# A change to a kernel

A Trainium2 kernel in raw Bass. Each change is traced through the code before it is run; then its result is given, and at the end why.

## The inputs

From the reference program:

~~~python
D_MODEL = 2048
BATCH = 1
SEQ = 256
DEPTH = 1
DEC_BATCH = 8
DEC_SEQ = 8
PAST_LEN = 256
PAGE_SIZE = 128
HEAD_DIM = 128
NSA_HEADS = 8
NSA_KV_HEADS = 2
NSA_GROUP = NSA_HEADS // NSA_KV_HEADS
CMP_LEN = 32
CMP_STRIDE = 16
SEL_BLOCK = 64
SEL_TOP_N = 16
WINDOW = 512
FORCE_BONUS = 1.0e4
MOBA_HEADS = 4
MOBA_BLOCK = 256
MOBA_TOP_K = 3
MEM_HEADS = 4
N_MEM = 256
NSA_Q_BLOCK = 64
MOBA_Q_BLOCK = 32
NSA_WIDTH = NSA_HEADS * HEAD_DIM
NSA_KV_WIDTH = NSA_KV_HEADS * HEAD_DIM
MOBA_WIDTH = MOBA_HEADS * HEAD_DIM
MEM_WIDTH = MEM_HEADS * HEAD_DIM
N_BRANCH = 3
IN_SPLITS = (NSA_WIDTH, 2 * NSA_KV_WIDTH, 2 * NSA_KV_WIDTH, 2 * NSA_KV_WIDTH, 3 * NSA_HEADS, NSA_WIDTH,
             MOBA_WIDTH, 2 * MOBA_WIDTH, MOBA_WIDTH, MEM_WIDTH, MEM_WIDTH, N_BRANCH * D_MODEL)
IN_WIDTH = sum(IN_SPLITS)
RMS_EPS = 1e-6
NEG_INF = -1e30
kernel_name = 'hybrid_nsa_moba_memory_step'
_drawn_inputs = setup_inputs
def setup_inputs(seed: int = 0) -> dict:
    key = jax.random.key(seed)
    ks = jax.random.split(key, 24)
    f32 = jnp.float32
    n_pages = PAST_LEN // PAGE_SIZE
    n_pool = (5 * DEC_BATCH * n_pages + 3) // 4
    win_rows = min(WINDOW, PAST_LEN)
    def nrm(k, shape, scale):
        return jax.random.normal(k, shape, f32) * scale
    page_table = jax.random.permutation(ks[0], n_pool)[:DEC_BATCH * n_pages].reshape(DEC_BATCH, n_pages).astype(jnp.int32)
    return {
        'x_prompt': nrm(ks[1], (BATCH, SEQ, D_MODEL), 1.0),
        'x_sample': nrm(ks[2], (DEC_BATCH, DEC_SEQ, D_MODEL), 1.0),
        'cache_cmp_kv': nrm(ks[3], (DEPTH, n_pool, PAGE_SIZE, 2, NSA_KV_HEADS, HEAD_DIM), 1.0),
        'cache_sel_kv': nrm(ks[4], (DEPTH, n_pool, PAGE_SIZE, 2, NSA_KV_HEADS, HEAD_DIM), 1.0),
        'cache_moba_kv': nrm(ks[5], (DEPTH, n_pool, PAGE_SIZE, 2, MOBA_HEADS, HEAD_DIM), 1.0),
        'cache_win_kv': nrm(ks[6], (DEPTH, DEC_BATCH, win_rows, 2, NSA_KV_HEADS, HEAD_DIM), 1.0),
        'cache_mem_kv': nrm(ks[7], (DEPTH, DEC_BATCH, N_MEM, 2, MEM_HEADS, HEAD_DIM), 1.0),
        'page_table': page_table,
        'mem_prompt': nrm(ks[8], (BATCH, N_MEM, D_MODEL), 1.0),
        'norm_g': 1.0 + nrm(ks[9], (DEPTH, D_MODEL), 0.1),
        'w_in': nrm(ks[10], (DEPTH, D_MODEL, IN_WIDTH), D_MODEL ** -0.5),
        'phi_pos': nrm(ks[11], (DEPTH, 2, CMP_LEN, HEAD_DIM), 0.1),
        'phi_w1': nrm(ks[12], (DEPTH, 2, CMP_LEN, HEAD_DIM, HEAD_DIM), (CMP_LEN * HEAD_DIM) ** -0.5),
        'phi_w2': nrm(ks[13], (DEPTH, 2, HEAD_DIM, HEAD_DIM), HEAD_DIM ** -0.5),
        'mem_norm_g': 1.0 + nrm(ks[14], (DEPTH, D_MODEL), 0.1),
        'w_mem_kv': nrm(ks[15], (DEPTH, D_MODEL, 2 * MEM_WIDTH), D_MODEL ** -0.5),
        'w_br_nsa': nrm(ks[16], (DEPTH, NSA_WIDTH, D_MODEL), NSA_WIDTH ** -0.5),
        'w_br_moba': nrm(ks[17], (DEPTH, MOBA_WIDTH, D_MODEL), MOBA_WIDTH ** -0.5),
        'w_br_mem': nrm(ks[18], (DEPTH, MEM_WIDTH, D_MODEL), MEM_WIDTH ** -0.5),
        'w_out': nrm(ks[19], (DEPTH, D_MODEL, D_MODEL), D_MODEL ** -0.5),
        'final_norm_g': 1.0 + nrm(ks[20], (D_MODEL,), 0.1),
    }
def setup_inputs(seed=0):
    import zlib
    import numpy as np
    out = dict(_drawn_inputs(seed))
    spreads = {}
    factors = {'phi_pos': 5.805}
    for name, (base, spread) in spreads.items():
        noise = np.random.default_rng([zlib.crc32(name.encode()), seed]).standard_normal(out[name].shape)
        drawn = base * np.exp(spread * noise) if base else spread * noise
        out[name] = jnp.asarray(drawn.astype(out[name].dtype))
    for name, factor in factors.items():
        out[name] = (out[name] * factor).astype(out[name].dtype)
    return out
~~~

## The kernel

This version passes the check below. Parts that the changes do not touch are left out, as marked.

~~~python
import numpy as np
import concourse.bass as bass
from concourse import mybir
from contextlib import ExitStack
P = 128
D_MODEL, SEQ, DEC_BATCH, DEC_SEQ, PAST, PAGE = 2048, 256, 8, 8, 256, 128
HD, NSA_H, GROUPS, MOBA_H, MEM_H, N_MEM = 128, 8, 2, 4, 4, 256
REP = NSA_H // GROUPS
CMP_LEN, CMP_STRIDE = 32, 16
N_CMP = SEQ // CMP_STRIDE - 1
EPS = 1e-6
NEG = -1e30
KB = D_MODEL // P
N_SMP = DEC_BATCH * DEC_SEQ
TOK = SEQ + N_SMP
HEADS = NSA_H + MOBA_H + MEM_H
PAGES = PAST // PAGE
KEYS_S = PAST + DEC_SEQ
SEQS = DEC_BATCH + 1
# ... lines 20 to 26 left out
HALF = TOK // 2
# ... lines 28 to 34 left out
AX = mybir.AxisListType.X
class Chain:
    def __init__(self, eng, sem):
        self.eng, self.sem, self.n, self.reg, self.per, self.at = eng, sem, 0, None, 0, 0
    def loop(self, reg, per):
        self.reg, self.per, self.at = reg, per, 0
# ... lines 41 to 43 left out
        self.reg, self.at = None, 0
    def add(self, ins):
        self.at += 1
        ins.then_inc(self.sem, 1)
        return self.n + self.at if self.reg is None else self.reg * self.per + (self.n + self.at)
    def wait(self, mark):
        self.eng.wait_ge(self.sem, mark)
    def link(self, ins):
        self.wait(self.add(ins))
    def settle(self):
        self.n, self.at = self.n + self.at, 0
def build(nc, A):
    ctx = ExitStack()
    with ctx:
        def sem(name):
            return ctx.enter_context(nc.semaphore(name))
# ... lines 60 to 63 left out
        def at(name, shape, dt, offset):
            size = 4 * int(np.prod(shape[1:]))
            assert offset % 32 == 0 and offset + size <= LIMIT - 64, (name, offset, size)
            return nc.alloc_sbuf_tensor_at(name, shape, dt, offset=offset)
# ... lines 68 to 76 left out
        ident = fixed("ident", [P, P])
        ones = fixed("ones", [P, P])
        gains = fixed("gains", [P, 3, KB])
        w_phi2 = fixed("w_phi2", [P, 2, P])
        dist = fixed("dist", [P, 2 * SEQ])
        mask_cmp = fixed("mask_cmp", [P, 2, CMP_STRIDE])
# ... lines 83 to 90 left out
        nmx = fixed("nmx", [P, 8])
        sums = fixed("sums", [P, 8])
        rsc = fixed("rsc", [P, 8])
        used_up = top[0]
        hid = fixed("hid", [P, 2, SEQS * GROUPS * N_CMP])
# ... lines 96 to 99 left out
        F = top[0]
        Z_, O_, Q_, K_, V_, G_ = F, F + 20480, F + 40960, F + 61440, F + 81920, F + 94208
# ... lines 102 to 127 left out
        o_t = at("o_t", [P, HEADS, TOK], f32, O_)
# ... lines 129 to 136 left out
        p_x = fixed("p_x", [P, 2, SEQ])
        assert top[0] <= K_ + 4 * 4 * TOK
        top[0] = G_ + 4608
        pt_ab = fixed("pt_ab", [P, 2, 512])
# ... lines 141 to 147 stand in the diff
        top[0] = K_ + 5632
        kt_nsa = fixed("kt_nsa", [P, 4, KEYS_S])
        kt_moba = fixed("kt_moba", [P, 4, KEYS_S])
        kt_mem = fixed("kt_mem", [P, 4, N_MEM])
# ... lines 152 to 155 left out
        vs_moba = fixed("vs_moba", [P, 2, 4 * P])
        vs_mem = fixed("vs_mem", [P, 2, 4 * P])
# ... lines 158 to 163 left out
        ptb_mem = fixed("ptb_mem", [P, 2, P])
        assert top[0] <= G_ + 4608
        top[0] = G_ + 4608
        vs_new = fixed("vs_new", [P, 8 * P])
        ptb_nsa = fixed("ptb_nsa", [P, 3, P])
        ptb_moba = fixed("ptb_moba", [P, 2, P])
# ... lines 170 to 184 left out
        bank = [ctx.enter_context(nc.psum_tensor(f"bank{n}", [P, 512], f32)) for n in range(8)]
        W, (S0, S1, S2, P0, P1, OB) = bank[:2], bank[2:]
# ... lines 187 to 189 left out
        def two(name):
            return [sem(f"{name}{u}") for u in range(2)]
        raw_ready, hi_ready, lo_ready, mm_done, w_free = [two(n) for n in ("raw_ready", "hi_ready", "lo_ready", "mm_done", "w_free")]
        v_out, g12_rdy = two("v_out"), two("g12_rdy")
        m_in, next_in = [[sem(f"{name}{n}") for n in range(4)] for name in ("m_in", "next_in")]
        x_in, first_in, second_in = [[sem(f"{name}{n}") for n in range(len(HEAD))] for name in ("x_in", "first_in", "second_in")]
        first_gd = [sem(f"first_gd{n}") for n in range(len(HEAD))]
        v_raw_in = [sem(f"v_raw_in{n}") for n in range(4)]
        v_hi_rdy, v_lo_rdy = sem("v_hi_rdy"), sem("v_lo_rdy")
        (gains_in, ones_rdy, second_hi, second_lo, next_hi, next_lo, x_squared, m_squared, x_summed, m_summed, ss_done, rms_v, rms_r, hi_x, lo_x, hi_m, lo_m, gn_in, gn_rdy, gn_done, gn_copied,
         consts_in, g_turned, g_tanh, g_rows, pages_in, cmp_in, cmp_in2, c_hi_rdy, c_lo_rdy, c_half, mem_back, pos_in, own_cmp, hid_x, hid_e, hid_rdy, kc_done,
         kc_rdy, im_v, im_r, im_rdy, v_turned, v_rows_rdy, kv_out, gate_wr, gate_rd, vnew_wr, win_wr) = [sem(n) for n in (
             "gains_in ones_rdy second_hi second_lo next_hi next_lo x_squared m_squared x_summed m_summed ss_done rms_v rms_r hi_x lo_x hi_m lo_m gn_in gn_rdy gn_done gn_copied "
             "consts_in g_turned g_tanh g_rows pages_in cmp_in cmp_in2 c_hi_rdy c_lo_rdy c_half mem_back pos_in own_cmp hid_x hid_e hid_rdy kc_done "
             "kc_rdy im_v im_r im_rdy v_turned v_rows_rdy kv_out gate_wr gate_rd vnew_wr win_wr").split()]
        (s_ready, vc_rdy, max_rdy, exp_done, p_ready, pt_ready, pt_copied, o_ready, o_copied, z_rdy, z_tanh, z_done, g0_rdy,
         smp_saved, pt_win_copied) = [sem(n) for n in ("s_ready vc_rdy max_rdy exp_done p_ready pt_ready pt_copied o_ready "
                                        "o_copied z_rdy z_tanh z_done g0_rdy smp_saved pt_win_copied").split()]
        (b_staged, kt_in, vs_in, bs_ready, vcs_ready, vcs_copied, vcs_wr, bmax_rdy, bexp_done, bp_ready, bpt_ready, bpt_copied, brow_ready,
         brow_copied, bo_ready, bo_copied, pad_zero, new_zero, pc_zero, pb_zero, bias_in) = [
            sem(n) for n in ("b_staged kt_in vs_in bs_ready vcs_ready vcs_copied vcs_wr bmax_rdy bexp_done bp_ready bpt_ready bpt_copied "
                             "brow_ready brow_copied bo_ready bo_copied pad_zero new_zero pc_zero pb_zero bias_in").split()]
        (oz_rdy, oz_hi_rdy, oz_lo_rdy, mrg_rdy, mrg_hi_rdy, mrg_lo_rdy, y_in, y_sums, y_half, y_put, y_pres, y_squared, y_ssd, y_v, y_r, y_turned, y_inv, y_gained, y_rdy, y_wr) = [
            sem(n) for n in ("oz_rdy oz_hi_rdy oz_lo_rdy mrg_rdy mrg_hi_rdy mrg_lo_rdy y_in y_sums y_half y_put y_pres y_squared y_ssd y_v y_r "
                             "y_turned y_inv y_gained y_rdy y_wr").split()]
        dve_chain = sem("dve_chain")
        carrier = sem("carrier")
        block = ctx.enter_context(nc.Block())
        def one(t, idx, n=TOK, first=0):
# ... lines 219 to 446 left out
        def _(act):
# ... lines 448 to 519 left out
            def turned_v(u, n, idx, m, new):
# ... lines 521 to 524 left out
                nc.scalar.activation(v_rows[:, :, bass.ds(idx * P, P)],
                                     tb[:, 0:256].rearrange("p (n d) -> p n d", n=2), ACT.Copy).then_inc(v_rows_rdy, 1)
# ... lines 527 to 536 left out
            for n in range(2):
                nc.scalar.activation(mem_rows[:, n, :], (S2, OB)[n][:], ACT.Copy, scale=st[:, 10 + n:11 + n]).then_inc(v_rows_rdy, 2)
# ... lines 539 to 545 left out
            def cmp_high(c, q0, q1, half=None):
                src, dst = raw_blocks(c, q0, q1, half), high_blocks(q0, q1, half)
                nc.scalar.activation(dst, src, ACT.Copy).then_inc(c_hi_rdy, 1)
# ... lines 549 to 552 left out
            act.wait_ge(cmp_in2, 16 * PAGES * 2 * (DEC_BATCH - FIRST_SEQS))
# ... lines 554 to 574 left out
            for n in range(4):
                act.wait_ge(v_raw_in[n], 16)
                nc.scalar.activation(w_hi[:, 1, 4 * n:4 * n + 4], raw[:, 1, 4 * n:4 * n + 4], ACT.Copy).then_inc(v_hi_rdy, 1)
            act.sem_inc(hi_ready[1], 1)
            act.wait_ge(vcs_ready, 1)
            nc.scalar.activation(vc_rows[0:DEC_BATCH * N_CMP].rearrange("p n e -> p (n e)"), S0[0:DEC_BATCH * N_CMP, 0:2 * P], ACT.Copy).then_inc(vcs_copied, 1)
            act.wait_ge(vcs_copied, 1)
            for n in range(2):
                act.dma_start(vc_dram[n * DEC_BATCH * N_CMP:(n + 1) * DEC_BATCH * N_CMP, :], vc_rows[0:DEC_BATCH * N_CMP, n, :]).then_inc(vcs_wr, 16)
# ... lines 584 to 588 left out
            def softmax_rows(p, n, bias):
                nc.scalar.activation(p, p, ACT.Exp, bias=bias, accum_out=sums[:, n:n + 1]).then_inc(exp_done, 1)
            with act.Fori(0, 3) as k:
                value_pair(k)
# ... lines 593 to 599 stand in the diff
                act.wait_ge(max_rdy, i * 4 + 3)
                softmax_rows(p_win[:, 0:128], 4, nmx[:, 4:5])
                softmax_rows(p_win[:, 128:384], 5, nmx[:, 5:6])
                act.wait_ge(max_rdy, i * 4 + 4)
                for q in range(2):
                    softmax_rows(cross_rows(i, q), 6 + q, nmx[:, 6 + q:7 + q])
            def sample_exps(b):
                act.wait_ge(bmax_rdy, b * 2 + 1)
                nc.scalar.activation(pb_past, pb_past, ACT.Exp, bias=nmx[:, 0:1], accum_out=sums[:, 0:1]).then_inc(bexp_done, 1)
# ... lines 609 to 611 left out
                nc.scalar.activation(pb_x, pb_x, ACT.Exp, bias=nmx[:, 2:3], accum_out=sums[:, 2:3]).then_inc(bexp_done, 1)
            def z_tanh_tile(u, i):
                split_hi(u, i + (J_Z + 1))
                act.wait_ge(z_rdy, i * 2 + u + 1)
                if i + u:
                    act.wait_ge(z_done, i * 2 + u)
                nc.scalar.activation(z_tmp[:], z_t[:, i * 2 + u, :], ACT.Tanh, scale=0.5).then_inc(z_tanh, 1)
            prompt_exps(0)
            value_pair(3)
            for u in range(2):
# ... lines 622 to 628 stand in the diff
                nc.scalar.activation(o_t[:, i + NSA_H, 0:SEQ], OB[:, SEQ:2 * SEQ], ACT.Copy).then_inc(o_copied, 1)
                if i + 1 < NSA_H:
                    prompt_exps(i + 1)
                else:
                    sample_exps(0)
                z_tanh_tile(1, i)
            def gate0_tile(u, b):
                split_hi(u, b + (J_G0 + 1))
                act.wait_ge(w_free[u], b + (J_G0 + 2))
                nc.scalar.activation(g0_t[:, b * 2 + u, :], g0_t[:, b * 2 + u, :], ACT.Tanh, scale=0.5).then_inc(g0_rdy, 1)
            for b in range(DEC_BATCH):
# ... lines 640 to 643 left out
                nc.scalar.activation(o_win[:], OB[:, 64:P], ACT.Copy).then_inc(bo_copied, 1)
                nc.scalar.activation(o_t[:, NSA_H:HEADS, SEQ + b * DEC_SEQ:SEQ + (b + 1) * DEC_SEQ].rearrange("p (q h) t -> p q h t", q=2),
                                     OB[:, P:2 * P].rearrange("p (h q t) -> p q h t", q=4, t=DEC_SEQ)[:, 0:2], ACT.Copy).then_inc(bo_copied, 1)
                gate0_tile(1, b)
            def oz_high(h0, h1):
                for h in range(h0, h1):
                    act.wait_ge(oz_rdy, h + 1)
                    nc.scalar.activation(oz_hi[:, h, :], oz[:, h % 2, :], ACT.Copy).then_inc(oz_hi_rdy, 1)
            oz_high(0, 4)
            for k in range(KB // 2):
# ... lines 654 to 660 left out
                for u in range(2):
                    split_hi(u, k * 3 + (J_MRG + 3))
                    act.wait_ge(mrg_rdy, k * 2 + u + 1)
                    nc.scalar.activation(mrg_hi[:, k * 2 + u, :], bt[:, 0, :], ACT.Copy).then_inc(mrg_hi_rdy, 1)
# ... lines 665 to 668 left out
            def gained_half(u, h):
                kb = KB - 2 + u
                act.wait_ge(y_put, 2 * h + u + 1)
                nc.scalar.activation(y_out[:, h, kb, :], y_t[:, kb, h * HALF:(h + 1) * HALF], ACT.Copy, scale=gains[:, 2, kb:kb + 1]).then_inc(y_gained, 1)
# ... lines 673 to 690 left out
        def _(dve):
            ch = Chain(dve, dve_chain)
# ... lines 693 to 702 left out
            def root_input(n, total, v_sem):
                nc.vector.tensor_scalar(rt[:, 0, 0:n], total, 1.0 / D_MODEL, EPS, ALU.mult, ALU.add).then_inc(v_sem, 1)
# ... lines 705 to 717 left out
            def key_tile(n, bk, j):
                dve.wait_ge(mm_done[n % 2], j + 2)
                nc.vector.tensor_tensor(kv_t[:, 4 + n, :], bk[:, 0:TOK], inv[:], ALU.mult).then_inc(w_free[n % 2], 1)
# ... lines 721 to 731 left out
            def add_quarter(sq, n, squared, summed):
                dve.wait_ge(squared, n + 1)
                nc.vector.tensor_tensor(sq[:, 0:4], sq[:, 0:4], sq[:, 4 * n:4 * n + 4], ALU.add).then_inc(summed, 1)
                dve.wait_ge(summed, n)
            def add_last(sq, total, summed):
                nc.vector.tensor_tensor(sq[:, 0:2], sq[:, 0:2], sq[:, 2:4], ALU.add).then_inc(summed, 1)
                dve.wait_ge(summed, 4)
                nc.vector.tensor_tensor(total, sq[:, 0, :], sq[:, 1, :], ALU.add).then_inc(summed, 1)
# ... lines 740 to 795 left out
            nc.vector.tensor_scalar(st[:, 8:10], P1[:, N_MEM:N_MEM + 2], 1.0 / D_MODEL, EPS, ALU.mult, ALU.add).then_inc(im_v, 1)
# ... lines 797 to 804 left out
            nc.vector.scalar_tensor_tensor(y, t, 1.5, y, ALU.add, ALU.mult).then_inc(im_rdy, 1)
            ch.settle()
            dve.wait_ge(g_tanh, 1)
            nc.vector.tensor_scalar(gate_rows[:], gate_rows[:], 0.5, 0.5, ALU.mult, ALU.add).then_inc(g_rows, 1)
# ... lines 809 to 812 left out
            for k in range(2):
                for u in range(2):
                    dve.wait_ge(mm_done[u], J_MEM + 2 + k)
                    nc.vector.tensor_tensor(kv_t[:, 12 + 2 * k + u, 0:N_MEM], ((S0, S1), W)[k][u][:, 0:N_MEM], inv_m[:], ALU.mult).then_inc(w_free[u], 1)
# ... lines 817 to 827 left out
            for k in range(2):
                for u in range(2):
# ... lines 830 to 832 left out
                    rows = kv_t[:, 2 * k + u, 0:SEQ].rearrange("p (g n s) -> p g s n", g=PAGES, s=CMP_STRIDE)
                    nc.vector.tensor_copy(cmp_t[:, k, 2 * DEC_BATCH + u, :].rearrange("p (g s n) -> p g s n", g=PAGES, s=CMP_STRIDE),
                                          rows).then_inc(own_cmp, 1)
                    split_lo(u, J_CMP + k + 1)
            ch.settle()
            def query_tile(u, j, slot):
                dve.wait_ge(mm_done[u], j + 2)
                nc.vector.scalar_tensor_tensor(slot, W[u][:, 0:TOK], SCALE, inv[:], ALU.mult, ALU.mult).then_inc(w_free[u], 1)
# ... lines 841 to 854 left out
            def hidden_in(c):
                first, second = ((S0, P0), (S1, P1))[c]
                rows = hx[:, c, 0:270].rearrange("p (q n) -> p q n", n=N_CMP)
# ... lines 858 to 860 left out
                nc.vector.scalar_tensor_tensor(rows, second[:, 0:288].rearrange("p (q n) -> p q n", n=CMP_STRIDE)[:, :, 1:CMP_STRIDE],
                                               st[:, c:c + 1], rows, ALU.add, ALU.add).then_inc(hid_x, 1)
            def hidden_out(c):
                dve.wait_ge(hid_e, c + 1)
                ch.link(nc.vector.tensor_scalar(he[:, c, 0:270], he[:, c, 0:270], 0.5, 0.5, ALU.mult, ALU.add))
                nc.vector.tensor_tensor(hid[:, c, :], hx[:, c, 0:270], he[:, c, 0:270], ALU.mult).then_inc(hid_rdy, 1)
# ... lines 867 to 889 left out
            nc.vector.tensor_copy(kc[:].rearrange("p s n -> p (s n)"), S2[:, 0:270]).then_inc(kc_rdy, 1)
            dve.wait_ge(kv_out, 32)
            dve.wait_ge(smp_saved, 2)
            for g in range(GROUPS):
                own = S2[:, (2 * DEC_BATCH + g) * N_CMP:(2 * DEC_BATCH + g + 1) * N_CMP]
                nc.vector.tensor_copy(kv_t[:, 3 + g, TOK - N_CMP:TOK], own)
                nc.vector.tensor_copy(kv_t[:, 4 + g, SEQ:SEQ + N_CMP], own).then_inc(kc_rdy, 1)
            def prompt_softmax(i):
# ... lines 898 to 906 stand in the diff
                dve.wait_ge(s_ready, i * 3 + 2)
                ch.link(nc.vector.scalar_tensor_tensor(p_win[:], dist[:, 128:512], slope, S1[:, 0:384], ALU.mult, ALU.add))
# ... lines 909 to 915 stand in the diff
                                                           dist[:, 128:512], slope_x, S2[:, 0:384], ALU.mult, ALU.add))
                    nc.vector.reduce_max(nmx[:, 6:7], cross_rows(i, 0), AX, negate=True)
                    nc.vector.reduce_max(nmx[:, 7:8], cross_rows(i, 1), AX, negate=True).then_inc(max_rdy, 1)
                else:
                    ch.link(nc.vector.scalar_tensor_tensor(p_x[:].rearrange("p q n -> p (q n)"),
                                                           dist[:], slope_x, S2[:],
                                                           ALU.mult, ALU.add))
                    nc.vector.reduce_max(nmx[:, 6:8], p_x[:], AX, negate=True).then_inc(max_rdy, 1)
                dve.wait_ge(exp_done, i * 8 + 6)
                ch.link(nc.vector.reciprocal(rsc[:, 0:6], sums[:, 0:6]))
# ... lines 926 to 933 stand in the diff
                scale_p(p_win[:, 128:384], 5, 1, 2).then_inc(p_ready, 1)
                dve.wait_ge(exp_done, i * 8 + 8)
                ch.link(nc.vector.reciprocal(rsc[:, 6:8], sums[:, 6:8]))
                nc.vector.tensor_scalar_mul(cross_rows(i, 0), cross_rows(i, 0), rsc[:, 6:7])
                nc.vector.tensor_scalar_mul(cross_rows(i, 1), cross_rows(i, 1), rsc[:, 7:8]).then_inc(p_ready, 1)
            def sample_softmax(b):
# ... lines 940 to 943 left out
                nc.vector.tensor_scalar_mul(nmx[:, 0:1], st[:, 2:3], -1.0).then_inc(bmax_rdy, 1)
# ... lines 945 to 947 left out
                nc.vector.tensor_scalar_mul(nmx[:, 2:3], st[:, 3:4], -1.0).then_inc(bmax_rdy, 1)
# ... lines 949 to 961 left out
            nc.vector.memset(vc_g[:], 0.0).then_inc(pc_zero, 1)
            nc.vector.memset(p_c[:], 0.0).then_inc(pc_zero, 1)
# ... lines 964 to 969 left out
            def z_scaled(u, i):
                dve.wait_ge(mm_done[u], i + (J_Z + 2))
                ch.link(nc.vector.tensor_tensor(z_t[:, i * 2 + u, :], W[u][:, 0:TOK], inv[:], ALU.mult))
                dve.sem_inc(w_free[u], 1)
                dve.sem_inc(z_rdy, 1)
                split_lo(u, i + (J_Z + 1))
            def z_gated(u, i):
                slot = z_t[:, i * 2 + u, :]
                dve.wait_ge(z_tanh, i * 2 + (u + 1))
                nc.vector.scalar_tensor_tensor(slot, z_tmp[:], 1.0, slot, ALU.add, ALU.mult).then_inc(z_done, 1)
            dve.wait_ge(vcs_wr, 32)
            for i in range(NSA_H):
                dve.wait_ge(pt_ready, i * 3 + 1)
                nc.vector.tensor_copy(pt_ab[:, 0, :], P0[:]).then_inc(pt_copied, 1)
                dve.wait_ge(pt_ready, i * 3 + 3)
                cols = 384 if i < MOBA_H else 512
                nc.vector.tensor_copy(pt_x[:].rearrange("p n q -> p (n q)")[:, 0:cols], S2[:, 0:cols]).then_inc(pt_copied, 1)
# ... lines 987 to 989 left out
                else:
                    dve.wait_ge(bias_in, 32)
                    dve.wait_ge(gate_rd, 24 * 16)
                    nc.vector.memset(pb[:, KEYS_S:3 * P - DEC_SEQ], 0.0).then_inc(pb_zero, 1)
                    dve.wait_ge(pb_zero, 1)
                    sample_softmax(0)
                z_gated(0, i)
                z_scaled(1, i)
                z_gated(1, i)
            def gate0_scaled(u, b):
                dve.wait_ge(mm_done[u], b + (J_G0 + 2))
                nc.vector.tensor_tensor(g0_t[:, b * 2 + u, :], W[u][:, 0:TOK], inv[:], ALU.mult).then_inc(w_free[u], 1)
            dve.wait_ge(z_done, HEADS)
            for b in range(DEC_BATCH):
# ... lines 1004 to 1006 left out
                for t, c in ((ptb_moba, 0), (ptb_mem, DEC_SEQ)):
                    nc.vector.tensor_copy(t[:].rearrange("p m (h t) -> p (m h) t", t=32)[:, :, c:c + DEC_SEQ],
                                          P1[:, 0:2 * P].rearrange("p (m t) -> p m t", t=32)[:, :, c:c + DEC_SEQ]).then_inc(bpt_copied, 1)
                dve.wait_ge(bpt_ready, b * 2 + 2)
                nc.vector.tensor_copy(ptb_nsa[:].rearrange("p n c -> p (n c)"), P0[:, 0:3 * P]).then_inc(bpt_copied, 1)
                gate0_scaled(0, b)
                dve.wait_ge(brow_ready, b + 1)
                nc.vector.tensor_copy(o_rows[:].rearrange("p n c -> p (n c)"), OB[:, 0:2 * P]).then_inc(brow_copied, 1)
                split_lo(0, b + (J_G0 + 1))
                if b + 1 < DEC_BATCH:
                    sample_softmax(b + 1)
                dve.wait_ge(bo_ready, b + 1)
                dve.wait_ge(bo_copied, 3 * b + 2)
                nc.vector.tensor_tensor(o_t[:, 0:NSA_H, SEQ + b * DEC_SEQ:SEQ + (b + 1) * DEC_SEQ],
                                        OB[:, 0:64].rearrange("p (h t) -> p h t", t=DEC_SEQ),
                                        o_win[:].rearrange("p (h t) -> p h t", t=DEC_SEQ), ALU.add).then_inc(bo_copied, 1)
                gate0_scaled(1, b)
                split_lo(1, b + (J_G0 + 1))
            def oz_split(h0, h1):
                for h in range(h0, h1, 2):
                    for u in range(2):
                        if h:
                            dve.wait_ge(oz_lo_rdy, h + u - 1)
                        nc.vector.scalar_tensor_tensor(oz[:, u, :], o_t[:, h + u, :], 0.5, z_t[:, h + u, :], ALU.mult,
                                                       ALU.mult).then_inc(oz_rdy, 1)
                    for u in range(2):
                        dve.wait_ge(oz_hi_rdy, h + u + 1)
                        nc.vector.tensor_tensor(oz_lo[:, h + u, :], oz[:, u, :], oz_hi[:, h + u, :].bitcast(f32),
                                                ALU.subtract).then_inc(oz_lo_rdy, 1)
            dve.wait_ge(o_copied, NSA_H)
            dve.wait_ge(bo_copied, 3 * DEC_BATCH)
            oz_split(0, 4)
            for k in range(KB // 2):
                for br in range(2):
                    for u in range(2):
                        dve.wait_ge(mm_done[u], k * 3 + (J_MRG + br + 2))
                        nc.vector.tensor_tensor(g12[:, u, br, :], W[u][:, 0:TOK], inv[:], ALU.mult).then_inc(w_free[u], 1)
# ... lines 1044 to 1046 left out
                for u in range(2):
                    banks = ((S0, S1, S2), (P0, P1, OB))[u]
                    dve.wait_ge(mm_done[u], k * 3 + (J_MRG + 4))
                    dve.wait_ge(g0_rdy, KB)
# ... lines 1051 to 1058 left out
                    nc.vector.tensor_tensor(bt[:, 0, :], bt[:, 0, :], bt[:, 2, :], ALU.add).then_inc(mrg_rdy, 1)
# ... lines 1060 to 1063 left out
            def out_block(u, k):
                dve.wait_ge(mm_done[u], k + (J_OUT + 2))
                nc.vector.scalar_tensor_tensor(one(y_t, k * 2 + u), W[u][:, 0:TOK], 0.5, one(y_t, k * 2 + u), ALU.mult,
                                               ALU.add).then_inc(w_free[u], 1)
# ... lines 1068 to 1076 left out
            def half_added(u, h):
                slot = y_t[:, KB - 2 + u, h * HALF:(h + 1) * HALF]
                bk = ((P0, P1), (S2, OB))[h][u]
                ch.link(nc.vector.scalar_tensor_tensor(slot, bk[:, 0:HALF], 0.5, slot, ALU.mult, ALU.add))
                return nc.vector.scalar_tensor_tensor(slot, bk[:, HALF:TOK], 0.5, slot, ALU.mult, ALU.add)
            def low_added(u):
                slot = y_t[:, KB - 2 + u, :]
# ... lines 1084 to 1088 left out
            def last_square(h):
                slot = y_t[:, KB - 1, h * HALF:(h + 1) * HALF]
# ... lines 1091 to 1093 left out
            def mean(h):
                dve.wait_ge(y_ssd, h + 1)
                nc.vector.tensor_scalar(v, S0[:, 256 * h:256 * h + 2], 1.0 / D_MODEL, EPS, ALU.mult, ALU.add).then_inc(y_v, 1)
            def newton(h):
# ... lines 1098 to 1104 left out
                for n in range(2):
                    nc.vector.tensor_scalar_mul(y_diag[:, n, :], ident[:], st[:, 3 + n:4 + n]).then_inc(y_turned, 1)
# ... lines 1107 to 1123 left out
            nc.vector.tensor_tensor(y_sum[:, 0, :], y_sum[:, 0, :], y_last[:, 1, :], ALU.add).then_inc(y_pres, 1)
# ... lines 1125 to 1142 left out
        def _(pe):
# ... lines 1144 to 1205 left out
            nc.tensor.matmul(P1[:, 0:TOK], ones[:], x_ss[:], start=True, stop=True).then_inc(ss_done, 1)
# ... lines 1207 to 1216 left out
            nc.tensor.matmul(P1[:, 0:N_MEM], ones[:], m_ss[:], start=True, stop=True).then_inc(ss_done, 1)
# ... lines 1218 to 1235 left out
            for t in range(4):
                u, j = t % 2, J_MEM + 2 + t // 2
                pe.wait_ge(lo_ready[u], j + 2)
                for i in range(4):
                    kb = 4 * t + i
                    high, low = (w[:, u, 4 * i:4 * i + 4, :].rearrange("p k c -> p (k c)") for w in (w_hi, w_lo))
                    for n in range(2):
                        out, rows = (S2, OB)[n], slice(n * P, (n + 1) * P)
# ... lines 1244 to 1275 left out
            nc.tensor.matmul(S2[:, 0:270], w_phi2[:, 0, :], hid[:, 0, :], start=True, stop=True).then_inc(kc_done, 1)
# ... lines 1277 to 1280 left out
            def first_value_pair():
                part(0, J_V, h_hi, h_lo, TOK, ALL)
                pe.wait_ge(hid_rdy, 2)
                for n in range(2):
                    rows = hid[:, 1, n * DEC_BATCH * N_CMP:(n + 1) * DEC_BATCH * N_CMP]
# ... lines 1286 to 1300 left out
            def prompt_scores(i):
# ... lines 1302 to 1304 left out
                c0 = N_CMP + P
                nc.tensor.matmul(S0[:, 0:c0], q_t[:, i, 0:P], flat[:, k0 - N_CMP:k0 + P], start=True, stop=True)
                nc.tensor.matmul(S0[:, c0:c0 + SEQ + N_CMP], q_t[:, i, P:SEQ], flat[:, k0:k0 + SEQ + N_CMP],
                                 start=True, stop=True).then_inc(s_ready, 1)
# ... lines 1309 to 1316 stand in the diff
                    nc.tensor.matmul(S2[:, 0:P], q_t[:, i + NSA_H, 0:P], kv_t[:, i + 8, P:SEQ], start=True, stop=True)
                nc.tensor.matmul(S2[:, c1 - P:c1], q_t[:, i + NSA_H, 0:P], kv_t[:, i + 8, 0:P], start=True, stop=True)
                nc.tensor.matmul(S2[:, c1:c1 + SEQ], q_t[:, i + NSA_H, P:SEQ], kv_t[:, i + 8, 0:SEQ],
                                 start=True, stop=True).then_inc(s_ready, 1)
            def prompt_turn(i):
                if i == 0:
# ... lines 1323 to 1329 stand in the diff
                pe.wait_ge(p_ready, i * 3 + 3)
                if i < MOBA_H:
                    flat = p_x[:].rearrange("p q n -> p (q n)")
                    for m in range(3):
                        mm = nc.tensor.transpose(S2[:, m * P:(m + 1) * P], flat[:, m * P:(m + 1) * P], ident[:])
                else:
                    for kb in range(2):
                        for q in range(2):
                            c0 = P * (kb ^ (1 - q))
                            mm = nc.tensor.transpose(S2[:, kb * SEQ + q * P:kb * SEQ + (q + 1) * P], p_x[:, q, c0:c0 + P], ident[:])
                mm.then_inc(pt_ready, 1)
            def prompt_values(i):
# ... lines 1342 to 1355 stand in the diff
                    flat = pt_x[:].rearrange("p n q -> p (n q)")
                    nc.tensor.matmul(OB[:, SEQ:2 * SEQ], v_rows[:, 0, (i + 4) * P:(i + 5) * P], flat[:, 0:SEQ], start=True, stop=False)
                    mm = nc.tensor.matmul(OB[:, SEQ + P:2 * SEQ], v_rows[:, 1, (i + 4) * P:(i + 5) * P], flat[:, SEQ:384],
                                          start=False, stop=True)
# ... lines 1360 to 1363 left out
                mm.then_inc(o_ready, 1)
            def sample_scores(b):
# ... lines 1366 to 1375 left out
                for h in range(MOBA_H):
                    nc.tensor.matmul(S1[32 * h:32 * h + 32, 0:KEYS_S], qb_pad[:, h, :], kt_moba[:, h, :], start=True, stop=False)
                for h in range(MEM_H):
                    mm = nc.tensor.matmul(S1[32 * h:32 * h + 32, DEC_SEQ:KEYS_S], qb_pad[:, MOBA_H + h, :], kt_mem[:, h, :], start=False, stop=True)
                mm.then_inc(bs_ready, 1)
            def sample_turn(b):
                pe.wait_ge(bp_ready, b * 2 + 1)
                for m in range(2):
                    nc.tensor.transpose(P0[:, m * P:(m + 1) * P], pb[:, m * P:(m + 1) * P], ident[:])
                pe.wait_ge(bp_ready, b * 2 + 2)
                for m in range(2):
                    mm = nc.tensor.transpose(P1[:, m * P:(m + 1) * P], pb[:, (3 + m) * P:(4 + m) * P], ident[:])
                mm.then_inc(bpt_ready, 1)
                nc.tensor.transpose(P0[:, 2 * P:3 * P], pb[:, 2 * P:3 * P], ident[:]).then_inc(bpt_ready, 1)
            def sample_values(b):
                pe.wait_ge(bpt_copied, b * 3 + 3)
                pe.wait_ge(vs_in, b * 144 + 144)
                if b == 0:
# ... lines 1394 to 1410 stand in the diff
                mm.then_inc(brow_ready, 1)
            def sample_columns(b):
                pe.wait_ge(brow_copied, b + 1)
                for m in range(2):
                    mm = nc.tensor.transpose(OB[:, m * P:(m + 1) * P], o_rows[:, m, :], ident[:])
                mm.then_inc(bo_ready, 1)
# ... lines 1417 to 1516 left out
def kernel(**inputs):
# ... lines 1518 to 1546 left out
    mask_cmp = np.zeros((P, 2, CMP_STRIDE), np.float32)
# ... lines 1548 to 1598 left out
        both = np.stack([kv[:, ks], kv[:, vs]], 1)
# ... lines 1600 to 1609 left out
~~~

## The check

Each version is built for the chip and then run in the instruction-level simulator with its race detector on. The run must end, and the outputs must be finite and agree with the reference within bounds. A version can fail by a data race, a semaphore race, a deadlock, NaN or inf, wrong values, a read of memory that it has not written, or a refusal by the build. The simulator fills memory that was never written with NaN and refuses most reads of bytes that still belong to an earlier tile.

## Change 1, to the kernel above

~~~diff
--- before.py
+++ after.py
@@ -141,7 +141,8 @@
         pt_x = fixed("pt_x", [P, 2, SEQ])
         vc_g = fixed("vc_g", [P, P])
         z_tmp = fixed("z_tmp", [P, TOK])
-        p_c = at("p_c", [P, 2, P], f32, Z_ + 15 * 4 * TOK)
+        p_c = at("p_c", [P, P], f32, Z_ + 15 * 4 * TOK)
+        p_cq = p_c[:, 0:64].rearrange("p (q n) -> p q n", q=2)
         top[0] = K_
         pb = fixed("pb", [P, 5 * P])
         o_rows = fixed("o_rows", [P, 2, P])
@@ -593,7 +594,7 @@
             def prompt_exps(i):
                 act.wait_ge(max_rdy, i * 4 + 1)
                 for q in range(2):
-                    softmax_rows(p_c[:, q, 0:N_CMP], q, nmx[:, q:q + 1])
+                    softmax_rows(p_cq[:, q, 0:N_CMP], q, nmx[:, q:q + 1])
                 act.wait_ge(max_rdy, i * 4 + 2)
                 softmax_rows(p_sel[:, 0:128], 2, nmx[:, 2:3])
                 softmax_rows(p_sel[:, 128:384], 3, nmx[:, 3:4])
@@ -622,7 +623,7 @@
                 act.wait_ge(v_out[u], 16 * 7)
             for i in range(NSA_H):
                 act.wait_ge(pt_ready, i * 3 + 2)
-                nc.scalar.activation(pt_ab[:, 1, :], P1[:], ACT.Copy).then_inc(pt_win_copied, 1)
+                nc.scalar.activation(pt_ab[:, 1, 0:384], P1[:, 0:384], ACT.Copy).then_inc(pt_win_copied, 1)
                 z_tanh_tile(0, i)
                 act.wait_ge(o_ready, i + 1)
                 nc.scalar.activation(o_t[:, i, 0:SEQ], OB[:, 0:SEQ], ACT.Copy)
@@ -898,9 +899,9 @@
                 slope = slopes[:, i:i + 1]
                 slope_x = slopes[:, i + NSA_H:i + NSA_H + 1]
                 dve.wait_ge(s_ready, i * 3 + 1)
-                nc.vector.tensor_tensor(p_c[:, 0, 0:N_CMP], S0[:, 0:N_CMP], mask_cmp[:, 0, 0:N_CMP], ALU.add)
-                ch.link(nc.vector.tensor_tensor(p_c[:, 1, 0:N_CMP], S0[:, 384 + N_CMP:384 + 2 * N_CMP], mask_cmp[:, 1, 0:N_CMP], ALU.add))
-                nc.vector.reduce_max(nmx[:, 0:2], p_c[:, :, 0:N_CMP], AX, negate=True).then_inc(max_rdy, 1)
+                nc.vector.tensor_tensor(p_cq[:, 0, 0:N_CMP], S0[:, 0:N_CMP], mask_cmp[:, 0, 0:N_CMP], ALU.add)
+                ch.link(nc.vector.tensor_tensor(p_cq[:, 1, 0:N_CMP], S0[:, 384 + N_CMP:384 + 2 * N_CMP], mask_cmp[:, 1, 0:N_CMP], ALU.add))
+                nc.vector.reduce_max(nmx[:, 0:2], p_cq[:, :, 0:N_CMP], AX, negate=True).then_inc(max_rdy, 1)
                 ch.link(nc.vector.scalar_tensor_tensor(p_sel[:], dist[:, 128:512], slope, S0[:, N_CMP:384 + N_CMP], ALU.mult, ALU.add))
                 nc.vector.reduce_max(nmx[:, 2:3], p_sel[:, 0:128], AX, negate=True)
                 nc.vector.reduce_max(nmx[:, 3:4], p_sel[:, 128:384], AX, negate=True).then_inc(max_rdy, 1)
@@ -909,7 +910,8 @@
                 nc.vector.reduce_max(nmx[:, 4:5], p_win[:, 0:128], AX, negate=True)
                 nc.vector.reduce_max(nmx[:, 5:6], p_win[:, 128:384], AX, negate=True).then_inc(max_rdy, 1)
                 if i % REP == 0:
-                    nc.vector.tensor_copy(vc_g[0:N_CMP, :], S1[0:N_CMP, 384:512]).then_inc(vc_rdy, 1)
+                    for r in range(0, 64, 32):
+                        nc.vector.tensor_copy(vc_g[r:r + N_CMP, :], S1[r:r + N_CMP, 384:512]).then_inc(vc_rdy, 1)
                 dve.wait_ge(s_ready, i * 3 + 3)
                 if i < MOBA_H:
                     ch.link(nc.vector.scalar_tensor_tensor(p_x[:].rearrange("p q n -> p (q n)")[:, 0:384],
@@ -926,8 +928,8 @@
                 def scale_p(p, n, q, br):
                     return nc.vector.tensor_scalar(p, p, rsc[:, n:n + 1], gate_rows[:, q, i * 3 + br:i * 3 + br + 1],
                                                    ALU.mult, ALU.mult)
-                scale_p(p_c[:, 0, 0:N_CMP], 0, 0, 0)
-                scale_p(p_c[:, 1, 0:N_CMP], 1, 1, 0)
+                scale_p(p_cq[:, 0, 0:N_CMP], 0, 0, 0)
+                scale_p(p_cq[:, 1, 0:N_CMP], 1, 1, 0)
                 scale_p(p_sel[:, 0:128], 2, 0, 1)
                 scale_p(p_sel[:, 128:384], 3, 1, 1).then_inc(p_ready, 1)
                 scale_p(p_win[:, 0:128], 4, 0, 2)
@@ -1309,8 +1311,9 @@
                 nc.tensor.matmul(S1[:, 0:128], q_t[:, i, 0:P], kv_t[:, g + 6, 0:P], start=True, stop=True)
                 mm = nc.tensor.matmul(S1[:, 128:384], q_t[:, i, P:SEQ], kv_t[:, g + 6, 0:SEQ], start=True, stop=True)
                 if i % REP == 0:
-                    mm = nc.tensor.matmul(S1[0:N_CMP, 384:512], hid[:, 1, (2 * DEC_BATCH + g) * N_CMP:(2 * DEC_BATCH + g + 1) * N_CMP],
-                                          w_phi2[:, 1, :], start=True, stop=True)
+                    for r in range(0, 64, 32):
+                        mm = nc.tensor.matmul(S1[r:r + N_CMP, 384:512], hid[:, 1, (2 * DEC_BATCH + g) * N_CMP:(2 * DEC_BATCH + g + 1) * N_CMP],
+                                              w_phi2[:, 1, :], start=True, stop=True)
                 mm.then_inc(s_ready, 1)
                 c1 = P if i < MOBA_H else SEQ
                 if i >= MOBA_H:
@@ -1323,7 +1326,8 @@
                     pe.wait_ge(v_rows_rdy, 12 + 2)
                 for n, (bk, p) in enumerate(((P0, p_sel), (P1, p_win))):
                     pe.wait_ge(p_ready, i * 3 + (n + 1))
-                    nc.tensor.transpose(bk[:, 384:512], p_c[:, n, :], ident[:])
+                    if n == 0:
+                        nc.tensor.transpose(bk[:, 384:512], p_c[:], ident[:])
                     for m in range(3):
                         mm = nc.tensor.transpose(bk[:, m * P:(m + 1) * P], p[:, m * P:(m + 1) * P], ident[:])
                     mm.then_inc(pt_ready, 1)
@@ -1342,14 +1346,16 @@
                 g = i // REP
                 pe.wait_ge(pt_copied, i * 2 + 2)
                 pe.wait_ge(pt_win_copied, i + 1)
-                pe.wait_ge(vc_rdy, g + 1)
+                pe.wait_ge(vc_rdy, 2 * g + 2)
                 pe.wait_ge(o_copied, i)
-                pt_sel, pt_win, pt_c = pt_ab[:, 0, :], pt_ab[:, 1, :], pt_ab[:, :, 384:512]
+                pt_sel, pt_win, pt_c = pt_ab[:, 0, :], pt_ab[:, 1, :], pt_ab[:, 0, 384:512]
                 nc.tensor.matmul(OB[:, 0:SEQ], v_rows[:, 0, g * P:(g + 1) * P], pt_sel[:, 0:SEQ], start=True, stop=False)
                 nc.tensor.matmul(OB[:, P:SEQ], v_rows[:, 1, g * P:(g + 1) * P], pt_sel[:, SEQ:384], start=False, stop=False)
                 nc.tensor.matmul(OB[:, 0:SEQ], v_rows[:, 0, (g + 2) * P:(g + 3) * P], pt_win[:, 0:SEQ], start=False, stop=False)
                 nc.tensor.matmul(OB[:, P:SEQ], v_rows[:, 1, (g + 2) * P:(g + 3) * P], pt_win[:, SEQ:384], start=False, stop=False)
-                nc.tensor.matmul(OB[:, 0:SEQ].rearrange("p (q c) -> p q c", q=2), vc_g[:], pt_c, start=False, stop=True)
+                for q in range(2):
+                    rows = slice(32 * q, 32 * q + 32)
+                    nc.tensor.matmul(OB[:, q * P:(q + 1) * P], vc_g[rows, :], pt_c[rows, :], start=False, stop=True)
                 if i == MOBA_H:
                     pe.wait_ge(mem_back, 1)
                 if i < MOBA_H:
@@ -1394,17 +1400,17 @@
                     pe.wait_ge(o_copied, NSA_H)
                 pe.wait_ge(bo_copied, 3 * b)
                 quarter = [slice(32 * n, 32 * n + 32) for n in range(4)]
-                for m in range(3):
+                for m in range(2):
                     for n, r in enumerate(quarter):
                         vs = (vs_sel, vs_win)[n // 2]
-                        values = vs[:, m, n % 2 * P:n % 2 * P + P] if m < 2 else vs_new[:, n * P:(n + 1) * P]
-                        nc.tensor.matmul(OB[r, 0:P], ptb_nsa[:, m, r], values, start=(m == 0), stop=(m == 2))
-                for m in range(3):
+                        nc.tensor.matmul(OB[r, 0:P], ptb_nsa[:, m, r], vs[:, m, n % 2 * P:n % 2 * P + P], start=(m == 0), stop=False)
+                for n, r in enumerate(quarter):
+                    nc.tensor.matmul(OB[r, 0:P], ptb_nsa[0:64, 2, r], vs_new[0:64, n * P:(n + 1) * P], start=False, stop=True)
+                for n, r in enumerate(quarter):
+                    nc.tensor.matmul(OB[r, P:2 * P], ptb_nsa[96:P, 2, r], vs_new[96:P, (4 + n) * P:(5 + n) * P], start=True, stop=False)
+                for m in range(2):
                     for n, r in enumerate(quarter):
-                        if m < 2:
-                            nc.tensor.matmul(OB[r, P:2 * P], ptb_moba[:, m, r], vs_moba[:, m, n * P:(n + 1) * P], start=(m == 0), stop=False)
-                        else:
-                            nc.tensor.matmul(OB[r, P:2 * P], ptb_nsa[:, 2, r], vs_new[:, (4 + n) * P:(5 + n) * P], start=False, stop=False)
+                        nc.tensor.matmul(OB[r, P:2 * P], ptb_moba[:, m, r], vs_moba[:, m, n * P:(n + 1) * P], start=False, stop=False)
                 for m in range(2):
                     for n, r in enumerate(quarter):
                         mm = nc.tensor.matmul(OB[r, P:2 * P], ptb_mem[:, m, r], vs_mem[:, m, n * P:(n + 1) * P], start=False, stop=(m == 1))
~~~

### Trace

1. The hunks, in order.
 - `p_c` shrinks from [P, 2, P] to [P, P], and `p_cq` views columns 0:64 as two blocks of 32.
 - `prompt_exps` uses `p_cq`.
 - The Act copy of `P1` into `pt_ab[:, 1]` shrinks to 384 columns.
 - The DVE mask add and max use `p_cq`.
 - `vc_g` is copied twice from `S1`, at partitions 0 and 32, and each copy increments `vc_rdy`.
 - `scale_p` uses `p_cq`.
 - PE writes the compressed values at `S1` partitions 0 and 32.
 - One transpose of `p_c` into `P0[:, 384:512]` replaces the two into `P0` and `P1`.
 - `prompt_values` waits for `2 * g + 2` and runs two K=32 matmuls instead of one.
 - `sample_values` contracts chunk 2 over rows 0:64 for the NSA product and 96:128 for the MoBA product, and moves the latter first.

2. Space and views. `p_c` takes 512 bytes at `Z_ + 15*1280`, where it took 1024, inside one slot of 1280 bytes. `p_cq[:, q, 0:N_CMP]` is columns 32q to 32q+14: 0..14 and 32..46. Nothing grows.

3. Who writes the other columns of `p_c`? The transpose reads all 128. `nc.vector.memset(p_c[:], 0.0)` covers columns 15..31, 47..63 and 64..127, and every later write under `p_cq` stays in 0..14 and 32..46. So the transposed rows 15..31 and 47..127 are zeros, not NaN. The tile's slot is `z_t[:, 15]`, first overwritten by `z_scaled(1, 7)`. That comes in DVE program order after `dve.wait_ge(pt_ready, 7*3 + 1)`, which the one transpose of `p_c` for i=7 precedes on PE.

4. Is the q=1 half of `p_c` final when PE reads it at n=0, where it was formerly read at n=1? The DVE order is `scale_p(p_cq[:, 0...])`, `scale_p(p_cq[:, 1...])`, the first `p_sel` part, then the second with `.then_inc(p_ready, 1)`. PE waits for `p_ready` 3i+1, which is that increment. The Trainium skill gives VectorE as a strict FIFO, so both scalings precede the increment. Before them, `exp_done` 8i+6 covers exps 0..5, both `p_cq` halves included.

5. Banks `P0` and `P1`. At n=0 PE fills `P0[:, 384:512]` and 0:384, so the DVE copy of `P0[:]` reads only written columns. At n=1 `P1` gets 0:384, and the Act copy now takes exactly `P1[:, 0:384]`. `pt_win` is read only in 0:256 and 256:384, and `pt_c` now names index 0 alone, so the unwritten tail `pt_ab[:, 1, 384:512]` has no reader.

6. The compressed product. Column p of `pt_c` row 32q+n holds query 128q+p and key n. `vc_g[32q+n, :]` holds value n. The product with `rows = 32q:32q+32` goes to `OB[:, q*P:(q+1)*P]`, the right query block. For q=0 the rows are 0..31, and for q=1 they are 32..63. Rows 15..31 and 47..63 are zero in `vc_g` by `memset(vc_g[:], 0.0)`. Both operands begin at partition 32q, a legal row tile.

7. The `S1` write. Lhs is [128, 15], so outputs are partitions 0..14 and 32..46 of columns 384:512. Each `start=True` clears bits over the bank in its own quadrant, but the scores in 0:384 are finished groups whose data stays. `mm.then_inc(s_ready, 1)` falls on the second matmul, and matmuls complete in order. The DVE copies read after `s_ready` 3i+2, starting at partitions 0 and 32, with the same rows written. 15 partitions from 32 stay inside one quadrant.

8. `vc_rdy` counts. i=0 gives 2, i=4 gives 4. Waits: i=0..3 ask 2, i=4..7 ask 4. i=3 cannot be starved, since 2 is already reached; i=4 needs both new copies. One engine makes every increment. Overwriting `vc_g` at i=4 against the reads by `prompt_values(3)` is decided by the loop order at lines 987 to 989 and after 1417, which are left out; the changed matmuls still precede `o_ready` of their trip.

9. Accumulation in `OB`. `OB[:, 0:SEQ]` starts on the first matmul, and the K=32 matmuls use `start=False` over columns whose bits are set, so each adds. The next group, `OB[:, SEQ:2*SEQ]` with `start=True`, begins after the last add. Could the neighbours collide? q=0 is row tile 0 and q=1 is row tile 32, both writing bank `OB` on all quadrants. The Trainium skill's PSUM page says that two TensorE writes from different row tiles into one bank and quadrant can raise a collision on silicon. They hit disjoint columns, on one in-order engine, with no wait between them. The printed check compares outputs in a simulator with a race detector; whether it models concurrent row tiles is not stated. This stays open as the main risk.

10. `sample_values`. `pb` spans: memset zeros columns 264:376, so chunk 2 (columns 256:384) has rows 0..7 as new NSA keys and rows 120..127 as columns 376..383. `S1[..., 0:KEYS_S]` of MoBA has its memory scores only from `DEC_SEQ` on, which fits a 264-column block beginning at 376, whose first 8 columns are the new MoBA keys. Rows 96:128 therefore hold the MoBA new keys and 0:64 the NSA ones. Where the compressed sample keys sit is left out; columns 264..319 map to rows 8..63, inside the NSA slice. The cut loses something only if a live row lies in 64..95, which no printed line shows.

11. Flags in the sample. NSA: m=0 starts and m=1 adds, per quadrant; chunk 2 adds with `stop=True`. Then MoBA's new-key matmul with `start=True` clears bits in the quadrant, after the NSA group's last add, so NSA data survives. MoBA m=0 and m=1 add with `start=False`, and the memory matmuls add last and increment `brow_ready`. `ptb_nsa` is covered by `bpt_copied` 3b+3 and `vs_new` by the kept waits. Row starts 0 (64 rows) and 96 (32 rows) are legal tiles. The same row-tile neighbourhood appears here.

12. Weighing. Counts, shapes, zero padding and bit handling close. The riskiest new accesses are the adjacent K=32 matmuls into `OB`, for which the in-order completion of matmuls stated for TensorE gives the sums their order, while the row-tile collision remains only possible. The forecast is that the version passes, with a PSUM conflict as the likeliest alternative.

Verdict before the run: it passes the check (chance of passing: 75 in 100).

### Result

The version failed with a data race.

~~~text
PsumBankConflict: PSUM bank conflict (core 0): PE WRITE(bank7) and the earlier PE WRITE(bank7) both use PSUM bank 7, partitions 0-31, and nothing orders them: the earlier instruction is PE instruction #2307 and engine PE is only synchronized with PE instructions through #2281. PSUM collision: two Tensor Engine matmuls from different row tiles (stationary operands at SBUF partitions 0 and 32, tiling mode 32x128) write the same PSUM bank quadrant (partitions 0-127 and 0-127) without ordering. The PE array runs different row tiles of one tiling mode concurrently; on trn2 this is NRT error 1004 (PSUM_COLLISION) at 4 or more fp32 columns per matmul and silently wrong sums at 1-2 columns.
Prior Instruction I-6031 :  PE Matmult out=[dt.float32@bank7_set:[[512, 128], [1, 128]]] in=[dt.float32@pt_ab_109_set+384:[[1024, 32], [1, 128]], dt.float32@vc_g_111_set:[[128, 32], [1, 128]]] start_tensor_calc=False stop_tensor_calc=True tile_size=(32, 128) tile_position=(0, 0) 
Current Instruction I-6032 :  PE Matmult out=[dt.float32@bank7_set+128:[[512, 128], [1, 128]]] in=[dt.float32@pt_ab_109_set+33152:[[1024, 32], [1, 128]], dt.float32@vc_g_111_set+4096:[[128, 32], [1, 128]]] start_tensor_calc=False stop_tensor_calc=True tile_size=(32, 128) tile_position=(32, 0) 
~~~

## Trying a fix

Step 9 found this fault. I-6031 is q=0, tile_position (0, 0), and I-6032 is q=1, tile_position (32, 0), both into bank7 (`OB`). Disjoint columns do not separate them. The q=1 matmul needs a wait on a completion increment attached to the q=0 matmul.

~~~diff
--- before.py
+++ after.py
@@ -205,6 +205,6 @@
              "kc_rdy im_v im_r im_rdy v_turned v_rows_rdy kv_out gate_wr gate_rd vnew_wr win_wr").split()]
         (s_ready, vc_rdy, max_rdy, exp_done, p_ready, pt_ready, pt_copied, o_ready, o_copied, z_rdy, z_tanh, z_done, g0_rdy,
-         smp_saved, pt_win_copied) = [sem(n) for n in ("s_ready vc_rdy max_rdy exp_done p_ready pt_ready pt_copied o_ready "
-                                        "o_copied z_rdy z_tanh z_done g0_rdy smp_saved pt_win_copied").split()]
+         smp_saved, pt_win_copied, oc_half) = [sem(n) for n in ("s_ready vc_rdy max_rdy exp_done p_ready pt_ready pt_copied o_ready "
+                                        "o_copied z_rdy z_tanh z_done g0_rdy smp_saved pt_win_copied oc_half").split()]
         (b_staged, kt_in, vs_in, bs_ready, vcs_ready, vcs_copied, vcs_wr, bmax_rdy, bexp_done, bp_ready, bpt_ready, bpt_copied, brow_ready,
          brow_copied, bo_ready, bo_copied, pad_zero, new_zero, pc_zero, pb_zero, bias_in) = [
@@ -1356,5 +1356,9 @@
                 for q in range(2):
                     rows = slice(32 * q, 32 * q + 32)
-                    nc.tensor.matmul(OB[:, q * P:(q + 1) * P], vc_g[rows, :], pt_c[rows, :], start=False, stop=True)
+                    if q:
+                        pe.wait_ge(oc_half, i + 1)
+                    mm = nc.tensor.matmul(OB[:, q * P:(q + 1) * P], vc_g[rows, :], pt_c[rows, :], start=False, stop=True)
+                    if q == 0:
+                        mm.then_inc(oc_half, 1)
                 if i == MOBA_H:
                     pe.wait_ge(mem_back, 1)
~~~

The q=0 matmul of trip i raises `oc_half` to i + 1, and q=1 waits for that count, so the two row tiles cannot overlap. The next increment follows the wait in PE order. Trips are already separated by `o_copied`. One semaphore is added. In `sample_values` the 64-row products use row 0 and the 32-row ones row 96, in two different tiling modes. Rows 64..95 of chunk 2 and the left-out waits remain the main risk. Chance of passing: 83 in 100.

The patched version stopped with an error in the simulator.

~~~text
RuntimeError: I-6033: start=False matmul into bank7 outside an open accumulation group in that PSUM bank (none started, already stopped, or the data belongs to another group): missing start=True?
~~~

### A second try, on top of the first

The first row-tile conflict is no longer reported, and a second fault that it hid now shows. The wait added between the two products moves the q=1 matmul from I-6032 to I-6033, the instruction named. The group in `OB[:, 0:SEQ]` opens at the first `pt_sel` product and holds four matmuls with `stop=False`. Change 1 then gives both halves `stop=True`, so q=0 closes the group and q=1 arrives with `start=False` after it, the message's case "already stopped". A `start=True` on q=1 would overwrite its sums, so the cure is to stop only at q=1. The memory-style branch already shows the pattern: its last matmul covers `OB[:, SEQ + P:2 * SEQ]` alone and closes the group over both halves. In `sample_values` each stop falls on its own quadrant's last matmul.

~~~diff
--- before.py
+++ after.py
@@ -1358,5 +1358,5 @@
                     if q:
                         pe.wait_ge(oc_half, i + 1)
-                    mm = nc.tensor.matmul(OB[:, q * P:(q + 1) * P], vc_g[rows, :], pt_c[rows, :], start=False, stop=True)
+                    mm = nc.tensor.matmul(OB[:, q * P:(q + 1) * P], vc_g[rows, :], pt_c[rows, :], start=False, stop=(q == 1))
                     if q == 0:
                         mm.then_inc(oc_half, 1)
~~~

With `stop=(q == 1)` the group stays open through q=0 and closes at q=1, before `OB[:, SEQ:2 * SEQ]` starts its own. Numbers do not change, and the `oc_half` order stays. The group check may still object in `sample_values`, but its starts and stops go per quadrant as they did before change 1. Rows 64..95 of chunk 2 still rest on left-out lines, so a wrong value there is the chief remaining risk. Chance of passing: 84 in 100.

The patched version passed the check.

The run confirms `oc_half` and `stop=(q == 1)` together; the `stop` edit alone was never tested, and the patched version was not run on a chip. The wait cures the conflict. "The memory-style branch" in the second cause is wrong: under `if i < MOBA_H:` that is the MoBA branch. No printed line shows another place to mend.

## Why change 1 failed

The deciding rule is on the Trainium skill's PSUM page: different row tiles may not write one bank and quadrant at once, and software must order them. Before the change, one matmul with all of `vc_g[:]` used a single row tile and was also the only one to close its group.

A chip would be harmed too: by that page and the message, four or more fp32 columns per matmul raise error 1004, and here there are 128.

The second fault has its own rule: the check lets a `start=False` matmul such as the q=1 one here add only to a group that is still open. By the same page `last_mm` has no observable effect on a chip, so that stop would not have changed the sums there, and the second edit only satisfies the check.

The trace in hindsight. Step 9 reached the exact pair and the rule, then left it open: "They hit disjoint columns, on one in-order engine". The PSUM page it cites states the rule by bank and quadrant, so columns are no defence, and it says that software must order row tiles. In-order start and end of matmuls was taken as ordering of the writes, although row tiles run concurrently.

Step 12 then ranked a stated hardware error as "only possible", on doubt about the simulator.

The second fault was printed as well. Step 9 weighed `start=False` and the bits, but not the `stop=True` that the loop gives to both halves. Step 11 followed the stops of the sample code, and the same count for `OB[:, 0:SEQ]` would have shown two.

Step 11 also calls the sample code "The same row-tile neighbourhood". It is not identical: the NSA slice has 64 rows at 0, the MoBA slice 32 rows at 96, and the message speaks of one tiling mode. The patched version keeps that pair in `OB` and passed the check.

To carry over. When matmuls of one tiling mode have operands in different row tiles, as when one matmul is cut along its contraction, check that no two of them write the same PSUM bank and quadrant unless the later waits for the completion of the earlier; in-order issue and disjoint columns do not separate them. Check too that only the last matmul of an accumulation group stops it.
